# A change to a kernel

A Trainium2 kernel in Tile. Each change is traced through the code before it is run; then its result is given, and at the end why.

## The inputs

From the reference program:

~~~python
D_MODEL = 1024
BATCH = 1
SEQ = 256
DEPTH = 2
CHUNK = 64
Q_BLOCK = 128
HEAD_DIM = 64
FOX_HEADS = 8
FOX_DIM = FOX_HEADS * HEAD_DIM
GLA_HEADS = 4
GLA_DK = 64
GLA_DV = 128
GLA_QK = GLA_HEADS * GLA_DK
GLA_V = GLA_HEADS * GLA_DV
GLA_RANK = 16
GLA_TAU = 16.0
MIX_WIDTH = FOX_DIM + GLA_V
IN_COLS = 3 * FOX_DIM + FOX_HEADS + 2 * GLA_QK + 2 * GLA_V + GLA_RANK
S5_GROUP = 16
S5_GROUPS = D_MODEL // S5_GROUP
S5_STATE = 64
D_FF = 2816
N_EXPERTS = 8
TOP_K = 2
EXPERT_FF = 2816
N_EVEN = (DEPTH + 1) // 2
N_ODD = DEPTH // 2
EPS = 1e-6
N_MIXERS = 2
D_PLE = 256
RMS_EPS = 1e-6
SSD_EXPAND = 2
SSD_D_INNER = SSD_EXPAND * D_MODEL
SSD_HEAD_DIM = 64
SSD_HEADS = SSD_D_INNER // SSD_HEAD_DIM
SSD_GROUPS = 8
SSD_D_STATE = 128
SSD_CONV = 5
SSD_CHUNK = 128
SSD_BC = SSD_GROUPS * SSD_D_STATE
SSD_CONV_DIM = SSD_D_INNER + 4 * SSD_BC
SSD_IN_DIM = SSD_D_INNER + SSD_CONV_DIM + 2 * SSD_HEADS
GRID_W = 64
NA_HEAD_DIM = 64
NA_HEADS = D_MODEL // NA_HEAD_DIM
NA_WIN_ROWS = 8
def setup_inputs(seed=0):
    out = dict(first_inputs(seed))
    for name, value in second_inputs(seed + 1).items():
        if name != "x":
            out[name + "_2"] = value
    return out
def setup_inputs(seed=0):
    import zlib
    import numpy as np
    out = dict(_drawn_inputs(seed))
    spreads = {}
    factors = {'e_gla_b2': 8.0,
     'e_gla_norm': 3.807,
     'o_norm_mix': 6.099,
     'o_mod_mix_b': 3.305,
     'o_lam_re': 64.0,
     'o_log_dt': 2.887,
     'o_b_re': 3.283,
     'o_c_re': 2.778,
     'o_c_im': 3.23,
     'ffn1_norm_2': 4.876,
     'mix_norm_2': 2.843,
     'ffn2_norm_2': 7.508,
     'ple_norm_2': 58.613,
     'ple_post_norm_2': 44.857,
     'ssd_d_2': 64.0,
     'ssd_norm_2': 3.977,
     'na_q_norm_2': 28.363,
     'na_k_norm_2': 28.62,
     'na_rpb_2': 64.0,
     'ssd_conv_b_2': 5.815}
    for name, (base, spread) in spreads.items():
        noise = np.random.default_rng([zlib.crc32(name.encode()), seed]).standard_normal(out[name].shape)
        drawn = base * np.exp(spread * noise) if base else spread * noise
        out[name] = __import__('jax').numpy.asarray(drawn.astype(out[name].dtype))
    for name, factor in factors.items():
        out[name] = (out[name] * factor).astype(out[name].dtype)
    return out
~~~

## The kernel

This version passes the check below. Parts that the changes do not touch are left out, as marked.

~~~python
import math
from contextlib import ExitStack, nullcontext
import numpy as np
import concourse.bacc as bacc
import concourse.bass as bass
import concourse.tile as tile
from concourse import mybir
F32 = mybir.dt.float32
FR = mybir.dt.float32r
I32 = mybir.dt.int32
U8 = mybir.dt.uint8
U32 = mybir.dt.uint32
AF = mybir.ActivationFunctionType
OP = mybir.AluOpType
AX = mybir.AxisListType
T = 256
D = 1024
KD = 8
FF = 2816
SEG = 256
NSEG = FF // SEG
# ... lines 22 to 27 stand in the diff
        ("gla_b2", "e_gla_b2", 2), ("final", "final_norm", 8), ("dskip", "o_d_skip", 8), ("b_omix", "o_mod_mix_b", 24),
        ("b_offn", "o_mod_ffn_b", 24), ("n_f1", "ffn1_norm_2", 16), ("n_mix", "mix_norm_2", 16), ("n_f2", "ffn2_norm_2", 16),
        ("n_ple", "ple_norm_2", 16), ("ple_post", "ple_post_norm_2", 16), ("conv_b", "ssd_conv_b_2", 48),
        ("ssd_norm", "ssd_norm_2", 16), ("conv_w", "ssd_conv_w_2", 240), ("ssd_d", None, 16), ("q_norm", None, 1),
        ("k_norm", None, 1), ("dt_bias", None, 1), ("a_log", None, 1), ("fox_fb", None, 1)]
NVEC = sum(n for _, _, n in VECS)
def lay_out(inp):
    inp = {k: np.asarray(v) for k, v in inp.items()}
    def part(w, k=None):
        return w.reshape(-1, 128, w.shape[-1]).transpose(1, 0, 2)
    def cut(w, ranges):
        return np.stack([part(np.concatenate([w[:, a:b] for a, b in r], 1)) for r in ranges])
    def every(w, width=256):
        return cut(w, [[(a, a + width)] for a in range(0, w.shape[1], width)])
    def tok(w, c0):
        return np.stack([part(w[s * 512:(s + 1) * 512, c0:c0 + 512]) for s in range(2)])
    f = np.float32
    o = {}
    o["x"] = part(inp["x"][0].T)
    special = {"ssd_d": np.repeat(inp["ssd_d_2"][0], 64), "q_norm": np.tile(inp["na_q_norm_2"][0], 2),
               "k_norm": np.tile(inp["na_k_norm_2"][0], 2)}
    for n, key in (("dt_bias", "ssd_dt_bias_2"), ("a_log", "ssd_a_log_2")):
        special[n] = np.concatenate([inp[key].reshape(-1), np.zeros(64, f)])
    fb = special["fox_fb"] = np.zeros(128, f)
    fb[0:8] = fb[32:40] = inp["e_fox_fb"][0]
    o["vecs"] = np.concatenate([(inp[key].reshape(-1) if key else special[n]).reshape(-1, 128).T for n, key, _ in VECS], 1)
# ... lines 54 to 58 left out
    o["e_fv"], o["e_gv"] = tok(w, 1024), tok(w, 2056)
    ws = np.zeros((D, 80), f)
# ... lines 61 to 66 left out
    for n in ("o_exp_gate", "o_exp_up"):
        o[n] = np.stack([every(w) for w in inp[n][0]])
    for n in ("ffn1_w_gu_2", "ffn2_w_gu_2", "ple_w_gate_2"):
        o[n] = np.stack([every(w) for w in inp[n]])
# ... lines 71 to 75 left out
    o["s5_lam"] = np.stack([pair(inp["o_lam_re"][0])[..., 0], pair(inp["o_lam_im"][0])[..., 0],
                            pair(np.repeat(inp["o_log_dt"][0][:, None], 64, 1))[..., 0]], 1)
    o["s5_b"] = np.stack([pair(inp["o_b_re"][0]), pair(inp["o_b_im"][0])], 1)
    o["s5_c"] = np.stack([pair(inp[n][0].transpose(0, 2, 1)) for n in ("o_c_re", "o_c_im")], 1)
    o["ple_p"] = np.stack([part(p[0].T) for p in inp["p_2"]])
# ... lines 81 to 88 left out
    o["na_qkv"] = np.stack([tok(w, c0 + 512 * half) for half in range(2) for c0 in (0, 1024, 2048)])
    dr = np.stack([np.arange(-2, 4), np.arange(-3, 3)]) + 7
    dc = np.clip(np.arange(64)[None, :] - np.arange(64)[:, None] + 15, 0, 30)
    rp = inp["na_rpb_2"][0][:, dr][:, :, :, dc]
    o["na_bias"] = rp.transpose(1, 3, 0, 2, 4).reshape(128, 16, 6, 64)
    return {k: np.ascontiguousarray(v) for k, v in o.items()}
# ... lines 95 to 98 left out
class Stream:
# ... lines 100 to 121 left out
    def _load(self, i):
# ... lines 123 to 139 left out
        off = 0
        for ap in self.plan[i][1]:
            _, k, c = ap.shape
            nc.sync.dma_start(t[:, off:off + k * c].rearrange("p (k c) -> p k c", c=c), ap)
            off += k * c
        assert off <= self.size
        self.raw[i] = (t, off)
    def _views(self, i, tiles):
        out, off = [], 0
        for ap in self.plan[i][1]:
            _, k, c = ap.shape
            out.append(tuple(t[:, off:off + k * c].rearrange("p (k c) -> p k c", c=c) for t in tiles))
            off += k * c
        return out
    def _prep(self, i):
# ... lines 155 to 167 left out
        for c in range(0, n, m):
            cs = slice(c, c + m)
            with self.K.tc.high_priority(offset=SPLIT_ORDER[k0]) if k0 in SPLIT_ORDER else nullcontext():
                nc.scalar.activation(hi[:, cs], t[:, cs], AF.Copy)
                nc.vector.tensor_sub(lo[:, cs], t[:, cs], f32(hi[:, cs]))
# ... lines 173 to 201 left out
class Kernel:
    def __init__(self, tc, A, ctx):
# ... lines 204 to 207 left out
        self.const = self.pool(tc.tile_pool(name="const", bufs=1))
# ... lines 209 to 226 left out
    def split(self, hi, lo, src):
        self.nc.scalar.activation(hi, src, AF.Copy)
        self.nc.vector.tensor_sub(lo, src, f32(hi))
    def stt(self, out, in0, scalar, in1, op0, op1):
        self.nc.vector.scalar_tensor_tensor(out, in0, scalar, in1, op0=op0, op1=op1)
    def setup(self):
        nc, const = self.nc, self.const
        self.x = const.tile([128, KD, T], F32, name="x")
        jp = const.tile([128, 128], I32, name="jp")
        nc.gpsimd.iota(jp, pattern=[[1, 128]], base=0, channel_multiplier=-1)
        self.ident = const.tile([128, 128], F32, name="ident")
        nc.vector.tensor_scalar(self.ident, jp, 0.0, None, op0=OP.is_equal)
        self.ones = const.tile([128, 128], F32, name="ones")
        nc.vector.memset(self.ones, 1.0)
        self.jp = jp
# ... lines 242 to 252 left out
    def silu_row(self):
        nc = self.nc
        self.srow = self.one.tile([128, D], F32, name="srow")
        nc.sync.dma_start(self.srow, self.A["c_row"].to_broadcast([128, D]))
# ... lines 257 to 264 left out
    def mod_plan(self, name, norm, part, pe):
# ... lines 266 to 269 left out
        def bias_of(c, src):
            o = out[:, 2 * c:2 * c + 2]
            bc = bias[:, part * 8 + 2 * c:part * 8 + 2 * c + 2]
            if part == 1:
                self.stt(o, src, 1.0, bc, OP.add, OP.add)
                nc.vector.tensor_mul(o, o, self.v["n_" + norm][:, 2 * c:2 * c + 2])
            else:
                nc.vector.tensor_add(o, src, bc)
        def on_pe(c):
            def fn(raw):
# ... lines 280 to 285 left out
                nc.scalar.activation(acc, b[:, 0:256], AF.Copy)
# ... lines 287 to 320 left out
    def sq_add(self, p, src, ss, gain=None, last=3):
        nc = self.nc
        sq = self.act.tile([128, 2, T], F32, name="sq", bufs=2)
        if gain is None:
            nc.scalar.activation(sq, src, AF.Square)
        else:
            for j in range(2):
                nc.scalar.activation(sq[:, j, :], src[:, j, :], AF.Square, scale=gain[:, j:j + 1])
# ... lines 329 to 338 left out
    def part_split(self, p, g):
        nc = self.nc
        for d in (2 * p, 2 * p + 1):
            nc.scalar.activation(self.hh[:, d, :], self.x[:, d, :], AF.Copy, scale=g[:, d:d + 1])
        for d in (2 * p, 2 * p + 1):
            self.stt(self.hl[:, d, :], self.x[:, d, :], g[:, d:d + 1], f32(self.hh[:, d, :]), OP.mult, OP.subtract)
    def rstd_from(self, v, r):
# ... lines 346 to 349 left out
        if n <= 8:
            nc.gpsimd.tensor_tensor(r, v, self.mhalf.to_broadcast([128, n]), op=OP.pow)
# ... lines 352 to 357 left out
        self.stt(r, m, 1.5, r, OP.add, OP.mult)
    def col_sums(self, out, ss):
        n = len(ss) - 1
        for i, t in enumerate(ss[1:] + ss[:1]):
# ... lines 362 to 387 left out
    def mod_norm(self, norm, row=None, pre=None):
# ... lines 389 to 395 left out
        if pre is not None:
            R = self.act.tile([128, T], F32, name="rstd", bufs=2)
            nc.vector.tensor_copy(R, row)
            for p in range(4):
                t = pre[:, 2 * p:2 * p + 2, :]
                nc.gpsimd.tensor_mul(t, t, R[:, None, :].to_broadcast([128, 2, T]))
                for d in (2 * p, 2 * p + 1):
                    nc.scalar.activation(self.hh[:, d, :], pre[:, d, :], AF.Identity, bias=sh[:, d:d + 1])
                for d in (2 * p, 2 * p + 1):
                    self.stt(self.hl[:, d, :], pre[:, d, :], sh[:, d:d + 1], f32(self.hh[:, d, :]), OP.add, OP.subtract)
            return
        for d in range(KD):
            t = self.one.tile([128, T], F32, name="mn", bufs=2)
            self.stt(t, self.x[:, d, :], a[:, d:d + 1], row, OP.mult, OP.mult)
            nc.scalar.activation(self.hh[:, d, :], t, AF.Identity, bias=sh[:, d:d + 1])
            self.stt(self.hl[:, d, :], t, sh[:, d:d + 1], f32(self.hh[:, d, :]), OP.add, OP.subtract)
    def h(self, k):
        return self.hh[:, k, :], self.hl[:, k, :]
    def proj(self, keys, evac, k_outer=False, K=KD, act=None):
# ... lines 415 to 431 left out
        for i, key in enumerate(keys):
# ... lines 433 to 438 left out
    def proj_tok(self, keys, evac, act=None, per=4, mid=None):
# ... lines 440 to 442 left out
        for s, key in enumerate(keys):
            w = self.W.take(key)
            for a in range(2):
                for k in range(per):
                    kk = s * per + k
                    h = act(kk)
                    hs = (h[0][:, a * 128:(a + 1) * 128], h[1][:, a * 128:(a + 1) * 128])
                    self.mm3(banks[a], hs, (w[0][:, k, :], w[1][:, k, :]), kk == 0, kk == n * per - 1)
# ... lines 451 to 478 left out
    def resid_const(self, p, acc, c):
        xs = self.x[:, 2 * p:2 * p + 2, :]
        self.stt(xs, acc, c, xs, OP.mult, OP.add)
    def resid_add(self, p, acc):
        xs = self.x[:, 2 * p:2 * p + 2, :]
        self.nc.vector.tensor_add(xs, xs, acc)
    def resid_gate(self, p, acc, g):
        for i in range(2):
            d = 2 * p + i
            self.stt(self.x[:, d, :], acc[:, i, :], g[:, d:d + 1], self.x[:, d, :], OP.mult, OP.add)
# ... lines 489 to 502 left out
    def ffn(self, key, tail, fold, end=None, mid=None):
# ... lines 504 to 507 left out
        with self.tc.tile_pool(name="ffn", bufs=1) as pool:
            def evac(s, bs):
                bg, bu = [b.rearrange("p (a t) -> p a t", a=2) for b in bs]
                g = pool.tile([128, 2, T], F32, name="gu", bufs=2)
                if fold:
                    u = pool.tile([128, 2, T], F32, name="up", bufs=2)
                    r = st['r'][:, None, :].to_broadcast([128, 2, T])
# ... lines 515 to 559 left out
    def even_plan(self):
# ... lines 561 to 565 left out
        for i, n in enumerate(("gq", "gk", "fq0", "fq1", "fk0", "fk1")):
# ... lines 567 to 579 left out
    def even_consts(self, pool, tmp):
        nc, A = self.nc, self.A
        E = self.E = {}
        E["fb"] = self.v["fox_fb"][:40, :]
        w2 = pool.tile([80, 256], F32, name="w2")
        nc.gpsimd.dma_start(w2[64:80, :], A["e_gla_w2"])
        E["w2"] = w2
# ... lines 587 to 597 left out
        E["hmf"], E["L"], E["R"] = hmf, L, R
        cm = pool.tile([128, T], F32, name="cmask")
        nc.gpsimd.memset(cm[:, 0:128], 0.0)
        nc.vector.tensor_scalar(cm[:, 128:256], self.jp, 0.0, NEG, op0=OP.is_gt, op1=OP.mult)
        E["cm"] = cm
# ... lines 603 to 605 left out
        E["go"] = go
# ... lines 607 to 614 left out
        for i, sh in enumerate((6, 5, 4, 3, 2, 1, 0)):
# ... lines 616 to 618 left out
            v.tensor_scalar(b, self.jp, 0.0, None, op0=OP.is_gt)
            v.tensor_scalar(a, a, 1.0, None, op0=OP.is_equal)
            v.tensor_tensor(lm[:, i, :], a, b, op=OP.mult)
        v.tensor_scalar(lm[:, 7, :], self.jp, 0.0, None, op0=OP.is_equal)
        E["lm"] = lm
    def log_sigmoid(self, out, x, t, scale):
        nc = self.nc
        self.stt(t, x, -1.0, x, OP.mult, OP.max)
# ... lines 627 to 629 left out
        self.stt(out, t, -scale, out, OP.mult, OP.add)
    def even_mixer(self, pool, tail):
        nc, tc, E = self.nc, self.tc, self.E
# ... lines 633 to 638 left out
        nc.scalar.activation(glr[64:80, :], bs[64:80, :T], AF.Copy)
        lf = pool.tile([40, T], F32, name="lf")
        nc.vector.tensor_scalar(lf, bs[0:40, :T], E["fb"][:, 0:1], None, op0=OP.add)
# ... lines 642 to 653 left out
        self.proj([("e", "gq")], lambda i, b: nc.scalar.activation(gq, v2(b), AF.Copy, scale=0.125))
        self.proj([("e", "gk")], lambda i, b: nc.vector.tensor_copy(gk, v2(b)))
        b = self.bank("acc")
        for a in range(2):
            self.mm(b[:, a * T:(a + 1) * T], E["w2"][64:80, a * 128:(a + 1) * 128], glr[64:80, :], start=a == 0)
# ... lines 659 to 664 left out
        for a in range(2):
            nc.vector.tensor_tensor_scan(bc[:, a, :], E["go"], la[:, a, :], 0.0, op0=OP.mult, op1=OP.add)
        self.log_sigmoid(lf, lf, pool.tile([40, T], F32, name="lft", tag="gG", bufs=2), 1.0)
        cum = pool.tile([40, T], F32, name="cum")
        nc.vector.tensor_tensor_scan(cum, self.ones[:40, 0:1].to_broadcast([40, T]), lf, 0.0, op0=OP.mult, op1=OP.add)
        nc.vector.tensor_copy(E["L"][0:8, :], cum[0:8, :])
        def q_evac(half):
            def f(i, b):
                for j in range(2):
                    for s in range(2):
                        nc.scalar.activation(fqz[s * 64:(s + 1) * 64, 4 * half + 2 * j + s, :], b[s * 64:(s + 1) * 64, j * T:(j + 1) * T],
                                             AF.Copy, scale=0.125)
# ... lines 677 to 683 left out
        def decay(m):
# ... lines 685 to 687 left out
            nc.vector.tensor_sub(gvw, bv, bv[:, :, m - 1:m].to_broadcast([128, T // m, 2 * m]))
            self.stt(G, G, -1.0, G, OP.mult, OP.min)
            nc.scalar.activation(G, G, AF.Exp)
            return G
        def q_heads(dst, G):
            for s in range(2):
                r = slice(s * 64, (s + 1) * 64)
                d = dst[r].rearrange("p (a s) t -> p a s t", s=2)[:, :, s, :]
                if G is None:
                    nc.scalar.activation(d, gq[r], AF.Copy)
# ... lines 698 to 828 left out
        oc = pool.tile([128, 4, T], F32, name="goc", tag="gqz1")
# ... lines 830 to 886 left out
    def poly_trig(self, pool, th, sn, vs):
# ... lines 888 to 896 left out
        for i, c in enumerate((c1, c2, c3)):
            self.stt(y, k, -c, th if i == 0 else y, OP.mult, OP.add)
# ... lines 899 to 902 left out
        for n, sg in ((7, -1), (5, 1), (3, -1)):
            self.stt(p, p, sg / f(n), z, OP.add, OP.mult)
        self.stt(sn, p, 1.0, y, OP.add, OP.mult)
        v.tensor_scalar(p, z, 1.0 / f(10), None, op0=OP.mult)
        for n, sg in ((8, -1), (6, 1), (4, -1), (2, 1)):
            self.stt(p, p, sg / f(n), z, OP.add, OP.mult)
        v.tensor_copy(vs, p)
        for _ in range(2):
            self.stt(p, vs, -1.0, self.one32, OP.mult, OP.add)
            v.tensor_mul(vs, sn, sn)
            v.tensor_scalar(vs, vs, 2.0, None, op0=OP.mult)
            self.stt(sn, sn, 2.0, p, OP.mult, OP.mult)
    def s5_tables(self, pool, rot, tmp):
        nc, A = self.nc, self.A
        v = nc.vector
        S = self.S = {}
# ... lines 919 to 952 left out
        cs, c2, s2 = t("s_cs"), t("s_c2"), t("s_s2")
        v.tensor_scalar(cs, vs, -1.0, 1.0, op0=OP.mult, op1=OP.add)
        v.tensor_mul(x, sn, sn)
        v.tensor_scalar(c2, x, -2.0, 1.0, op0=OP.mult, op1=OP.add)
        self.stt(s2, sn, 2.0, cs, OP.mult, OP.mult)
# ... lines 958 to 962 left out
        def cmul(pr_, pi_, xr, xi, cr, ci, neg=False):
            shape = [128, 8, 4, 16]
            pr_, pi_, xr, xi = [w if len(w.shape) == 4 else w.rearrange("p (d q) k -> p d q k", d=8) for w in (pr_, pi_, xr, xi)]
            cr, ci = [w.rearrange("p (d q) -> p d q", d=8)[:, :, :, None].to_broadcast(shape) for w in (cr, ci)]
            fs = (g.tensor_add, g.tensor_sub) if neg else (g.tensor_sub, g.tensor_add)
            for o, p, q, f in ((pr_, (xr, cr), (xi, ci), fs[0]), (pi_, (xi, cr), (xr, ci), fs[1])):
# ... lines 969 to 980 left out
        nc.scalar.activation(Co[:, 1], Co[:, 1], AF.Copy, scale=-1.0)
        cmul(Co[:, 2], Co[:, 3], Co[:, 0], Co[:, 1], ar, ai, neg=True)
        n = 2
        while n < 128:
# ... lines 985 to 992 left out
            for q0 in range(0, 32, nq):
                qs = slice(q0, q0 + nq)
                cb, sb = cn[:, qs, None].to_broadcast([128, nq, n]), sn_[:, qs, None].to_broadcast([128, nq, n])
                for out, w, z, f in ((C, cb, sb, g.tensor_sub), (N, sb, cb, g.tensor_add)):
# ... lines 997 to 1001 left out
    def s5_mixer(self, pool, tail):
        nc, S = self.nc, self.S
# ... lines 1004 to 1016 left out
        def weights(d):
            qs = slice(4 * d, 4 * d + 4)
            CX = cx[d % 2]
            for s in range(2):
                rs = slice(64 * s, 64 * s + 64)
                act.activation(zz[rs, :, :, :, s, :].rearrange("p i q j k -> p (i q j) k"), S["B"][rs, d].rearrange("p i q j k -> p (i q j) k"), AF.Copy)
                act.activation(zb[rs, :, :, s, :].rearrange("p i q k -> p (i q) k"), S["B"][rs, d, :, :, 1, :].rearrange("p i q k -> p (i q) k"), AF.Copy)
                act.activation(CX[rs, 0:4, :, s, :], S["Co"][rs, :, qs, :], AF.Copy)
                act.activation(CX[rs, 4:6, :, s, :], S["Co"][rs, 0:4:2, qs, :], AF.Copy, scale=-1.0)
# ... lines 1026 to 1030 left out
            act.activation(LT, b.rearrange("p (i s) -> p i s", i=4), AF.Copy)
# ... lines 1032 to 1035 left out
            for r in range(4):
                q = 2 * (r % 2) + r // 2
                rs, ws = slice(32 * r, 32 * r + 32), slice(32 * q, 32 * q + 32)
                act.activation(K0[rs, rs], b[ws, ws], AF.Copy)
            w[d] = LT, CX.rearrange("p i q g k -> p i (q g k)"), K0
        def inputs(d, ub):
            u = pool.tile([128, 2, 128], F32, name="u", bufs=2)
            act.activation(u, eo(ub), AF.Copy)
            us = pool.tile([128, 2, 128], F32, name="us", bufs=2)
            for r in range(4):
                for j in range(2):
                    o = 64 * (r // 2) + 32 * j
                    act.activation(us[o:o + 32, r % 2, :], u[32 * r:32 * r + 32, j, :], AF.Copy)
            st[d], st[d, "s"] = u, us
        def states(d, half):
# ... lines 1051 to 1053 left out
            rs = slice(64 * half, 64 * half + 64)
            for q in range(2):
                for i in range(2):
                    self.mm(bv[:, q, i, :], LT[rs, 2 * i + q, :], st[d, "s"][rs, q, :], q == 0 and i == 0)
            q0 = 4 * d + half
            bc = lambda t: t[:, q0:q0 + 3:2, None, :].to_broadcast([128, 2, 2, 128])
# ... lines 1060 to 1066 left out
            for q in range(2):
                for i in range(2):
                    v.tensor_tensor_scan(x[:, q, i, :], S["rho"][:, q0 + 2 * q:q0 + 2 * q + 1].to_broadcast([128, 128]), t1[:, q, i, :], 0.0,
# ... lines 1070 to 1074 left out
        def outputs(d, half):
# ... lines 1076 to 1081 left out
            for n, (x, i, c) in enumerate(st.pop((d, half))):
                for q in range(2):
                    r = 2 * half + q
                    rs, ws = slice(32 * r, 32 * r + 32), slice(32 * (2 * q + half), 32 * (2 * q + half) + 32)
                    self.mm(y[rs, 1, :], CX[:, c, ws], x[:, q, i, :], False, n == 3)
                    self.mm(y[rs, 0, 1:128], CX[:, c + 2 if c < 2 else 5, ws], x[:, q, i, 0:127], False, n == 3)
# ... lines 1088 to 1092 left out
            self.stt(eo(yd), u, self.v["dskip"][:, d:d + 1], y, OP.mult, OP.add)
            act.activation(t, yd, AF.Square)
            act.activation(t, t, AF.Copy, scale=0.044715, bias=1.0)
# ... lines 1096 to 1138 left out
    def moe_plan(self):
        A = self.A
        def src(name, e, s):
            def f():
                i = bass.ds(self.moe_ids()[e], 1) if e else slice(0, 1)
# ... lines 1144 to 1147 left out
        for e in range(8):
            for s in range(NSEG + 1):
                if s < NSEG:
                    self.W.add(("m", e, 'g', s), src("o_exp_gate", e, s))
                    self.W.add(("m", e, 'u', s), src("o_exp_up", e, s))
                if s:
                    self.W.add(("m", e, 'd', s - 1), src("o_exp_down", e, s - 1))
# ... lines 1155 to 1164 left out
    def moe_route(self, pool, tmp):
# ... lines 1166 to 1200 left out
        for a in range(2):
            v.tensor_scalar(gate[:, a, :], oh[:, a, 0, :], g[:, a, 0:1], None, op0=OP.mult)
            self.stt(gate[:, a, :], oh[:, a, 1, :], g[:, a, 1:2], gate[:, a, :], OP.mult, OP.add)
        tri = tmp.tile([128, 128], F32, name="tri")
        v.tensor_scalar(tri, self.jp, 0.0, None, op0=OP.is_gt)
# ... lines 1206 to 1211 left out
        self.stt(pos, b[:, 0:16].rearrange("p (a e) -> p a e", a=2), 4096.0, asn, OP.add, OP.mult)
# ... lines 1213 to 1216 left out
        v.tensor_scalar(u8, cnt, 128.5, None, op0=OP.is_gt)
        v.memset(u8[:, 0:1], 0.0)
        v.tensor_tensor_scan(no, self.ones[:, 0:1].to_broadcast([128, 8]), u8, 0.0, op0=OP.mult, op1=OP.add)
        self.stt(star, no, 1.0, u8, OP.is_equal, OP.mult)
        self.stt(star[:, 7:8], no[:, 7:8], 0.0, star[:, 7:8], OP.is_equal, OP.add)
        v.tensor_scalar(no, star, -1.0, 1.0, op0=OP.mult, op1=OP.add)
        def turns(x, n, name):
            o, w = pool.tile([128, n, 8], F32, name=name), tmp.tile([128, n, 8], F32, name="w" + name)
            bc = lambda t: t[:, None, :].to_broadcast([128, n, 8])
# ... lines 1226 to 1228 left out
            v.tensor_mul(w[:, :, 0:7], x[:, :, 7:8].to_broadcast([128, n, 7]), bc(star)[:, :, 0:7])
# ... lines 1230 to 1240 left out
        for i, src in enumerate((hh, hl)):
            for a in range(2):
                for half in range(2):
                    b = self.bank("acc")
                    for j in range(4):
                        self.tr(b[:, j * 128:(j + 1) * 128], f32(src[:, 4 * half + j, a * 128:(a + 1) * 128]))
# ... lines 1247 to 1249 left out
                    else:
                        nc.scalar.activation(o, b, AF.Copy)
# ... lines 1252 to 1260 left out
        v.tensor_scalar(ip, self.jp, 31, None, op0=OP.bitwise_and)
# ... lines 1262 to 1268 left out
    def moe_beyond(self, pool):
# ... lines 1270 to 1274 left out
        v.tensor_tensor(ov, cnt, cap, op=OP.is_gt)
        v.tensor_tensor_scan(od, self.ones[:, 0:1].to_broadcast([128, 8]), ov, 0.0, op0=OP.mult, op1=OP.add)
# ... lines 1277 to 1280 left out
        v.tensor_sub(rel, pos, cap[:, None, :].to_broadcast([128, 2, 8]))
        for i in range(3):
            self.stt(w, od, float(i + 1), ov, OP.is_equal, OP.mult)
# ... lines 1284 to 1298 left out
    def moe_select_one(self, pool, P, out, e, which, tag, slot="slot"):
# ... lines 1300 to 1308 left out
        S = pool.tile([128, T], FR, name="mS" + tag, bufs=2 * n)
        nc.scalar.activation(S, b[:, :T], AF.Copy)
# ... lines 1311 to 1328 left out
    def moe_gather_one(self, P, hg, k):
# ... lines 1330 to 1337 left out
        for e in range(ne):
            src = b[:, :2 * n].rearrange("p (i e s) -> p i e s", i=2, e=ne)[:, :, e, :]
            if e:
                nc.vector.tensor_copy(hg[e][:, k], src)
            else:
                nc.scalar.activation(hg[e][:, k], src, AF.Copy)
    def moe_extra(self, pool):
        nc, M = self.nc, self.M
        P, ((S, gs),) = self.moe_select(pool, [(M["pos"][:, :, 7], M["gate"][:, :, 7])], "x", "slotx")
        Sx = pool.tile([128, 2, T], F32, name="mSxc")
        for c in range(2):
            nc.scalar.activation(Sx[:, c, :], f32(S), AF.Copy, scale=M["par"][:, c:c + 1])
# ... lines 1350 to 1356 left out
        nc.scalar.activation(hx, b[:, :256].rearrange("p (k s) -> p k s", k=KD), AF.Copy)
        st = {}
        def gu(i, s):
            def f(raw):
# ... lines 1361 to 1370 left out
                nc.scalar.activation(sx[0:64], b[64:128], AF.Copy)
                nc.vector.tensor_add(sx[0:64], sx[0:64], b[0:64])
                nc.scalar.activation(sy, sx[32:64], AF.Copy)
# ... lines 1374 to 1393 left out
        for s in range(NSEG):
            for i, n in enumerate("gu"):
                self.W.also["m", 7, n, s] = gu(i, s)
            self.W.also["m", 7, 'd', s] = down(s)
        def end():
            yx = pool.tile([128, 512], F32, name="msx", bufs=1)
            nc.scalar.activation(yx, st["y"], AF.Copy, scale=gs[:, 0:1])
            return lambda d: (yx[:, (d % 4) * 128:(d % 4 + 1) * 128], Sx[:, d // 4, :])
        return end
    def moe_block(self, pool, hg, S, gs, take, done, tag, extra=None, between={}):
# ... lines 1404 to 1408 left out
        def gu(s):
            b = self.bank("pj")
            for i, n in enumerate("gu"):
# ... lines 1412 to 1425 left out
        def down(s):
            w = take('d', s)
            mh, ml = m.pop(s)
            for j in range(2):
                for c in range(2):
                    cs = slice(c * 512, (c + 1) * 512)
                    self.mm3(y[c], (mh[:, j, :], ml[:, j, :]), (w[0][:, j, cs], w[1][:, j, cs]), s == 0 and j == 0, s == NSEG - 1 and j == 1)
# ... lines 1433 to 1442 left out
        for c in range(2):
            nc.scalar.activation(yh[:, c, :], y[c], AF.Copy, scale=gs[:, 0:1])
            self.stt(yl[:, c, :], y[c], gs[:, 0:1], f32(yh[:, c, :]), OP.mult, OP.subtract)
        g = self.mod["offn", 2]
        ex = extra() if extra else None
        def back(p):
            b = self.bank("acc")
            for i in range(2):
                d = 2 * p + i
                for part, yy in enumerate((yh, yl)):
# ... lines 1453 to 1457 left out
    def moe(self, pool):
# ... lines 1459 to 1461 left out
        def prep(q):
# ... lines 1463 to 1469 left out
            def gather(k):
                if not k:
                    sel.update(zip(es, out))
                    st["hg"] = self.moe_slots(pool, 2, "")
                    hgs.update(zip(es, st["hg"]))
# ... lines 1475 to 1479 left out
        for e in range(8):
            if e == 1:
                self.moe_beyond(M["pool"])
            parts = {s: [f] for s, f in enumerate(back)}
            if e % 2 == 1 and e + 1 < 8:
                for s, f in enumerate(prep(e // 2 + 1)):
# ... lines 1486 to 1519 left out
    def final_fold(self):
# ... lines 1521 to 1540 left out
        def end():
# ... lines 1542 to 1560 left out
            def later():
                for d in range(KD):
                    self.stt(self.x[:, d, :], self.x[:, d, :], gf[:, d:d + 1], R1, OP.mult, OP.mult)
            return r2, R, later
        return end
    def ssd_plan(self):
        A, W = self.A, self.W
        W.add(("ssd", "dt"), A["ssd_dt"])
        for g in range(8):
            for i, n in enumerate("xfbz"):
                W.add(("ssd", n, g), A["ssd_cols"][4 * g + i])
        self.down_plan(("ssd", "o"), A["ssd_w_out_2"][0], 16)
    def ssd_consts(self, pool):
# ... lines 1574 to 1581 stand in the diff
        na = S["na"] = pool.tile([64, 32], F32, name="sna")[:, 0:1]
        nc.scalar.activation(na, self.v["a_log"][:64, :], AF.Exp)
        nc.vector.tensor_scalar(na, na, -1.0, None, op0=OP.mult)
        S["cz"] = {}
        for n, k in (("x", 2), ("f", 1), ("b", 1)):
            for i in range(k):
                z = S["cz"][n, i] = pool.tile([128, 2, T + 4], F32, name=f"cz{n}{i}")
                nc.gpsimd.memset(z[:, :, 0:2], 0.0)
                nc.gpsimd.memset(z[:, :, T + 2:T + 4], 0.0)
    def ssd_dt(self, pool, b, r):
        nc, S = self.nc, self.S
# ... lines 1593 to 1597 left out
        self.stt(e, x, -1.0, x, OP.mult, OP.max)
# ... lines 1599 to 1604 left out
        for n in (15, 13, 11, 9, 7, 5, 3):
            self.stt(p, p, 2.0 / n, s2, OP.add, OP.mult)
        self.stt(p, p, 2.0, s, OP.add, OP.mult)
        dt = e
        self.stt(dt, x, 0.0, p, OP.max, OP.add)
        dta, cum = s, x
        v.tensor_scalar(dta, dt, S["na"], None, op0=OP.mult)
        v.tensor_tensor_scan(cum[0:32, :], S["go"][0:32, :], dta[0:32, :], 0.0, op0=OP.mult, op1=OP.add)
        v.tensor_tensor_scan(cum[32:64, ::-1], S["go"][32:64, :], dta[32:64, ::-1], 0.0, op0=OP.mult, op1=OP.add)
        S["dram"] = self.dram.tile([64, T], F32, name="cumd")
        nc.gpsimd.dma_start(S["dram"], cum)
        v.tensor_scalar(dt, dt, 1e-37, None, op0=OP.max)
        nc.scalar.activation(dt, dt, AF.Ln)
# ... lines 1618 to 1649 stand in the diff
        nc, S = self.nc, self.S
        v = nc.vector
        v2 = lambda b: b.rearrange("p (a t) -> p a t", a=2)
        ssy = self.sums("ssb")
        yh, yl = pool.tile([128, 16, T], FR, name="yh"), pool.tile([128, 16, T], FR, name="yl")
        st, D_ = {}, {}
        conv_t = {"x": lambda g: (2 * g, 2 * g + 1), "f": lambda g: (16 + g, 24 + g), "b": lambda g: (32 + g, 40 + g)}
        def conv(n, g, b):
            z = S["cz"][n, g % 2 if n == "x" else 0]
            v.tensor_mul(z[:, :, 2:T + 2], v2(b), st["r"][:, None, :].to_broadcast([128, 2, T]))
            c = pool.tile([128, 2, T], F32, name="cv" + n, bufs=2)
            cw, cb = self.v["conv_w"], self.v["conv_b"]
            tl = conv_t[n](g)
            for j in range(2):
                nc.scalar.activation(c[:, j, :], z[:, j, 0:T], AF.Identity, scale=cw[:, tl[j]:tl[j] + 1], bias=cb[:, tl[j]:tl[j] + 1])
# ... lines 1665 to 1676 stand in the diff
        def gate(g, b):
            z = pool.tile([128, 2, T], F32, name="sz", bufs=2)
            v.tensor_mul(z, v2(b), st["r"][:, None, :].to_broadcast([128, 2, T]))
            nc.scalar.activation(z, z, AF.Silu)
            D_["z", g] = z
        def scan(g, tag="acc"):
            E = D_.pop(("E", g))
            xs, fb, bb, sz = [D_.pop((n, g)) for n in "xfbz"]
            b = self.bank(tag)
            for c in range(2):
                for j in range(2):
                    self.tr(b[:, c * 256 + j * 128:c * 256 + (j + 1) * 128], xs[:, j, c * 128:(c + 1) * 128])
            xd = pool.tile([128, 2, 4, 64], F32, name="xd", bufs=2)
            with self.tc.high_priority(offset=100):
                nc.scalar.activation(xd, b.rearrange("p (c h e) -> p c h e", c=2, h=4), AF.Copy)
            for r, bc in enumerate((fb, bb)):
                b = self.bank(tag)
# ... lines 1694 to 1703 stand in the diff
            yb = self.bank(tag)
            jobs = ((0, 0, 0, 256, 0), (0, 1, 128, 256, 2), (1, 1, 0, 256, 1), (1, 0, 0, 128, 0))
            for n, (r, c, t0, t1, i) in enumerate(jobs):
                for h in range(4):
                    o = yb[64 * (h % 2):64 * (h % 2) + 64, (h // 2) * T:(h // 2 + 1) * T]
                    self.mm(o[:, t0:t1], xd[:, c, h, :], E[r][:, h].rearrange("p i t -> p (i t)")[:, i * 128:i * 128 + t1 - t0],
                            n == 0 and h < 2, n == 3)
# ... lines 1711 to 1717 stand in the diff
                nc.scalar.activation(yh[:, d, :], sz[:, j, :], AF.Copy, scale=gn[:, d:d + 1])
                self.stt(yl[:, d, :], sz[:, j, :], gn[:, d:d + 1], f32(yh[:, d, :]), OP.mult, OP.subtract)
            self.sq_add(g, sz, ssy, last=7)
        w0, w1 = self.W.take(("ssd", "dt")), self.W.take(("ssd", "x", 0))
        b0, b1 = self.bank("pj"), self.bank("pj")
        for k in range(KD):
            self.mm3(b0[:64, :T], (w0[0][:, k, :], w0[1][:, k, :]), self.h(k), k == 0, k == KD - 1)
            for j in range(2):
                js = slice(j * 128, (j + 1) * 128)
                self.mm3(b1[:, j * T:(j + 1) * T], (w1[0][:, k, js], w1[1][:, k, js]), self.h(k), j == 0 and k == 0, k == KD - 1)
        st["r"] = self.norm_end()[1]
        self.W.done(("ssd", "dt"), ("ssd", "x", 0))
        self.ssd_dt(pool, b0, st["r"])
        conv("x", 0, b1)
        for g in range(8):
            for n in "xfb":
                if (n, g) != ("x", 0):
# ... lines 1735 to 1744 stand in the diff
            v.tensor_mul(t, acc, row["r"][:, None, :].to_broadcast([128, 2, T]))
            xs = self.x[:, 2 * p:2 * p + 2, :]
            v.tensor_add(xs, xs, t)
            tail(p)
        dn = self.Down(self, ("ssd", "o"), 16, t2)
        scan(7, "pj")
        scan_out(7, "pj")
# ... lines 1752 to 1755 left out
    def na_plan(self):
        A, W = self.A, self.W
        for half in range(2):
            for i, n in enumerate("qkv"):
# ... lines 1760 to 1762 left out
    def na_consts(self, pool, tmp):
# ... lines 1764 to 1777 left out
        v.tensor_scalar(m, d, 0.0, NEG, op0=OP.is_lt, op1=OP.mult)
        v.tensor_scalar(u, d, 15.0, NEG, op0=OP.is_gt, op1=OP.mult)
        v.tensor_add(m, m, u)
        def bias(quarter):
            hs = slice(4 * quarter, 4 * quarter + 4)
            nc.gpsimd.dma_start(bt[:, hs], A["na_bias"][:, hs])
            for h in range(4 * quarter, 4 * quarter + 4):
                nc.gpsimd.tensor_add(bt[:, h], bt[:, h], m[:, None, :].to_broadcast([128, 6, 64]))
# ... lines 1786 to 1788 left out
    def na(self, pool, tail):
# ... lines 1790 to 1800 left out
        def qk(half, i):
            def f(a, b):
                t = raw[half, i, a] = pool.tile([128, 512], F32, name="nqk", bufs=4)
                sq = pool.tile([128, 512], F32, name="nsq", bufs=1)
                nc.scalar.activation(t, b, AF.Copy, scale=rc["r"][:, a:a + 1])
# ... lines 1806 to 1811 left out
        def vproj(half):
            def f(a, b):
                nc.scalar.activation(vt[half][:, a, :], b, AF.Copy, scale=rc["r"][:, a:a + 1])
            self.proj_tok(keys("v", half), f)
        def qk_norm(half):
# ... lines 1817 to 1820 left out
            for i in range(2):
                for a in range(2):
                    t = raw.pop((half, i, a))
                    rr = r[:, (2 * i + a) * 8:(2 * i + a + 1) * 8][:, :, None].to_broadcast([128, 8, 64])
# ... lines 1825 to 1829 left out
                    ts = slice(a * 128, (a + 1) * 128)
                    bv = b.rearrange("p (j t) -> p j t", j=4)
                    if i == 0:
                        for s in range(2):
                            rs = slice(64 * s, 64 * s + 64)
                            o = qz[half][rs].rearrange("p (j s) t -> p j s t", s=2)[:, :, s, ts]
                            nc.scalar.activation(o, bv[rs], AF.Copy, scale=N["qg"][rs, :])
# ... lines 1837 to 1853 left out
        def pv(h, P, ob, tag):
# ... lines 1855 to 1860 left out
            if h % 2:
                nc.scalar.activation(pt, b.rearrange("p (s t) -> p s t", s=2), AF.Copy)
# ... lines 1863 to 1869 left out
        def quarter(qd, tags, between=()):
# ... lines 1871 to 1889 left out
            v.tensor_mul(o, ob.rearrange("p (a h e) -> p a h e", a=2, h=4), ri[:, :, :, None].to_broadcast([128, 2, 4, 64]))
# ... lines 1891 to 1930 left out
    def embed(self, i, pool, name):
# ... lines 1932 to 1936 left out
        for p in range(4):
            b = self.bank("pj")
            for j in range(2):
                d = 2 * p + j
                for k in range(2):
                    ds = slice(d * 128, (d + 1) * 128)
                    self.mm3(b[:, j * T:(j + 1) * T], (w[0][:, k, ds], w[1][:, k, ds]), (ph[:, k, :], pl[:, k, :]), j == 0 and k == 0, k == 1)
            nc.scalar.activation(t[:, 2 * p:2 * p + 2, :], b.rearrange("p (a t) -> p a t", a=2), AF.Copy)
        nc.gpsimd.dma_start(o, t)
        self.W.done(("pp", i))
    def embed_norm(self, i, pool):
# ... lines 1948 to 1955 left out
        for d in range(KD):
            self.stt(pp[:, d, :], pp[:, d, :], post[:, d:d + 1], r, OP.mult, OP.mult)
        return pp
    def ple(self, i, pool, pp, hs, tail):
        nc = self.nc
        st = {}
        act = lambda k: (hs[0][:, k, :], hs[1][:, k, :])
        def evac(p, b):
# ... lines 1964 to 1966 left out
            nc.vector.tensor_mul(t, b.rearrange("p (a t) -> p a t", a=2), st["r"][:, None, :].to_broadcast([128, 2, T]))
            nc.scalar.activation(t, t, AF.Sigmoid)
            nc.vector.tensor_mul(t, t, pp[:, 2 * p:2 * p + 2, :])
            xs = self.x[:, 2 * p:2 * p + 2, :]
            nc.vector.tensor_add(xs, xs, t)
# ... lines 1972 to 1976 left out
    def build(self, out, units):
# ... lines 1978 to 1983 left out
        nxt = dict(zip(units, units[1:] + ["out"]))
        gains = {"f1": "n_f1", "ssd": "n_mix", "na": "n_mix", "f2": "n_f2", "ple": "n_ple"}
        mods = {"even": "emix", "effn": "effn", "s5": "omix", "moe": "offn"}
        def prep(u, p):
# ... lines 1988 to 1990 left out
            if u in mods:
# ... lines 1992 to 1994 left out
                if u == "moe" and u != first:
                    if p == 0:
                        self.xa = self.s5p.tile([128, KD, T], F32, name="yg")
                    for d in (2 * p, 2 * p + 1):
                        nc.scalar.activation(self.xa[:, d, :], self.x[:, d, :], AF.Copy, scale=self.mod["offn", 1][:, d:d + 1])
# ... lines 2000 to 2081 left out
        for n, u in enumerate(units):
# ... lines 2083 to 2094 left out
            elif u == "effn":
# ... lines 2096 to 2101 left out
                with tc.tile_pool(name="s5t", bufs=1) as st:
# ... lines 2103 to 2105 left out
            elif u == "s5":
                if u == first:
                    self.s5c = es.enter_context(tc.tile_pool(name="s5c", bufs=1))
                    self.s5r = rx.enter_context(tc.tile_pool(name="s5r", bufs=1, side="right"))
                    with tc.tile_pool(name="s5t", bufs=1) as st:
# ... lines 2111 to 2174 left out
def kernel(**inputs):
# ... lines 2176 to 2186 left out
    got = np.asarray(r.results[0]["out_0_dram"])
    return np.ascontiguousarray(got.transpose(1, 0, 2).reshape(D, T).T)[None]
~~~

## The check

Each version is built for the chip and then run in the instruction-level simulator with its race detector on. The run must end, and the outputs must be finite and agree with the reference within bounds. A version can fail by a data race, a semaphore race, a deadlock, NaN or inf, wrong values, a read of memory that it has not written, or a refusal by the build. The simulator fills memory that was never written with NaN and refuses most reads of bytes that still belong to an earlier tile. Tile gives a tile its slot at its first write; tiles of one tag take their slots in the order in which the code first writes them, while other ready work may be reordered; a deadlock over slots is found when the kernel is built.

## Change 1, to the kernel above

~~~diff
--- before.py
+++ after.py
@@ -22,6 +22,7 @@
 MID = 3
 EPS = 1e-6
 NEG = -1e30
+LOGMAX = 88.722
 SPLIT_ORDER = {"s": -30, "f1_0": -100, "e": -200, "f2_0": 50}
 VECS = [("c", "c", 8), ("n_emix", "e_norm_mix", 8), ("b_emix", "e_mod_mix_b", 24), ("n_effn", "e_norm_ffn", 8),
         ("b_effn", "e_mod_ffn_b", 24), ("n_omix", "o_norm_mix", 8), ("n_offn", "o_norm_ffn", 8), ("gla_norm", "e_gla_norm", 1),
@@ -1574,8 +1575,8 @@
         nc = self.nc
         S = self.S = {}
         S["mask"] = [pool.tile([128, 128], F32, name=f"smask{i}") for i in range(2)]
-        for m, op in zip(S["mask"], (OP.is_lt, OP.is_gt)):
-            nc.vector.tensor_scalar(m, self.jp, 0.0, NEG, op0=op, op1=OP.mult)
+        for m, op in zip(S["mask"], (OP.is_ge, OP.is_le)):
+            nc.vector.tensor_scalar(m, self.jp, 0.0, None, op0=op)
         go = S["go"] = pool.tile([64, T], F32, name="sgo")
         nc.gpsimd.memset(go, 1.0)
         nc.gpsimd.memset(go.rearrange("p (c i) -> p c i", i=128)[:, :, 0:1], 0.0)
@@ -1618,32 +1619,26 @@
         off = s2[:, 0:128]
         for o, c, l in ((0, 0, 127), (32, 1, 128)):
             rs, cs = slice(o, o + 32), slice(c * 128, (c + 1) * 128)
-            self.stt(off[rs], dt[rs, cs], cum[rs, l:l + 1], cum[rs, cs], OP.add, OP.subtract)
+            self.stt(off[rs], cum[rs, cs], cum[rs, l:l + 1], dt[rs, cs], OP.subtract, OP.subtract)
         v.tensor_sub(p, cum, dt)
         b = self.bank("ms")
-        for i, src in enumerate((p[:, 0:128], p[:, 128:256], off)):
+        for i, src in enumerate((p[:, 0:128], off, p[:, 128:256])):
             self.tr(b[:, 64 * i:64 * (i + 1)], src)
         tok = S["tok"] = pool.tile([128, 3, 2, 32], F32, name="stok")
         v.tensor_copy(tok, b[:, :192].rearrange("p (i r h) -> p i r h", i=3, r=2))
     def ssd_decay(self, pool, g):
         nc, S = self.nc, self.S
-        cr = pool.tile([128, 2, 4, T], F32, name="crow", bufs=1)
         src = S["dram"].rearrange("(r h) t -> r h t", r=2)[:, 4 * g:4 * g + 4, :]
-        for r in range(2):
-            nc.sync.dma_start(cr[:, r], src[r][None].to_broadcast([128, 4, T]))
         out = []
         for r in range(2):
-            E = pool.tile([128, 4, 3, 128], F32, name="E", bufs=3)
-            hs = slice(4 * g, 4 * g + 4)
-            for c in range(2):
-                d = E[:, :, 2 * c, :]
-                cc = S["tok"][:, c, r, hs][:, :, None].to_broadcast([128, 4, 128])
-                nc.gpsimd.tensor_sub(d, cr[:, r, :, c * 128:(c + 1) * 128], cc)
-                nc.gpsimd.tensor_add(d, d, S["mask"][r][:, None, :].to_broadcast([128, 4, 128]))
-            oc = S["tok"][:, 2, r, hs][:, :, None].to_broadcast([128, 4, 128])
-            t = slice(128, 256) if r == 0 else slice(0, 128)
-            nc.gpsimd.tensor_add(E[:, :, 1, :], cr[:, r, :, t], oc)
+            E = pool.tile([128, 4, 3, 128], F32, name="E", bufs=4)
+            for i, n, t in ((0, 2, 0), (2, 1, 128)) if r == 0 else ((0, 1, 0), (1, 2, 0)):
+                nc.sync.dma_start(E[:, :, i:i + n, :].rearrange("p h i t -> p h (i t)"), src[r][None, :, t:t + n * 128].to_broadcast([128, 4, n * 128]))
             out.append(E)
+        for r, E in enumerate(out):
+            cc = S["tok"][:, :, r, 4 * g:4 * g + 4].rearrange("p i h -> p h i")
+            nc.vector.tensor_sub(E, E, cc[:, :, :, None].to_broadcast([128, 4, 3, 128]))
+            nc.vector.tensor_scalar(E[:, :, 0::2, :], E[:, :, 0::2, :], LOGMAX, None, op0=OP.min)
             nc.scalar.activation(E, E, AF.Exp)
         return out
     def ssd(self, pool, tail):
@@ -1665,12 +1660,7 @@
             for k in range(1, 5):
                 for j in range(2):
                     w = cw[:, 48 * k + tl[j]:48 * k + tl[j] + 1]
-                    if n == "x" and j:
-                        t = pool.tile([128, T], F32, name="cvt", bufs=1)
-                        nc.gpsimd.tensor_mul(t, z[:, j, k:k + T], w.to_broadcast([128, T]))
-                        nc.gpsimd.tensor_add(c[:, j], c[:, j], t)
-                    else:
-                        self.stt(c[:, j, :], z[:, j, k:k + T], w, c[:, j, :], OP.mult, OP.add)
+                    self.stt(c[:, j, :], z[:, j, k:k + T], w, c[:, j, :], OP.mult, OP.add)
             with self.tc.high_priority(offset=-100) if n == "x" else nullcontext():
                 nc.scalar.activation(c, c, AF.Silu)
             D_[n, g] = c
@@ -1694,10 +1684,13 @@
                 c0, c1 = slice(0, 128), slice(128, 256)
                 for i, (s, t) in enumerate(((c0, c0), (c0, c1) if r == 0 else (c1, c0), (c1, c1))):
                     self.mm(b[:, i * 128:(i + 1) * 128], bc[:, 0, s], bc[:, 1, t], i == 0, i == 2)
-                cb = b[:, None, 0:384].to_broadcast([128, 4, 384])
+                cb = pool.tile([128, 3, 128], F32, name="scb", bufs=2)
+                b = b[:, 0:384].rearrange("p (i t) -> p i t", i=3)
                 e = E[r].rearrange("p h i t -> p h (i t)")
                 with self.tc.high_priority(offset=100):
-                    v.tensor_mul(e, e, cb)
+                    v.tensor_mul(cb[:, 0::2], b[:, 0::2], S["mask"][r][:, None, :].to_broadcast([128, 2, 128]))
+                    nc.scalar.activation(cb[:, 1], b[:, 1], AF.Copy)
+                    v.tensor_mul(e, e, cb.rearrange("p i t -> p (i t)")[:, None, :].to_broadcast([128, 4, 384]))
             D_["s", g] = E, xs, xd, sz
         def scan_out(g, tag="acc"):
             E, xs, xd, sz = D_.pop(("s", g))
@@ -1711,7 +1704,7 @@
             for j in range(2):
                 d = 2 * g + j
                 self.stt(xs[:, j, :], xs[:, j, :], self.v["ssd_d"][:, d:d + 1], yb[:, j * T:(j + 1) * T], OP.mult, OP.add)
-            nc.gpsimd.tensor_mul(sz, sz, xs)
+            v.tensor_mul(sz, sz, xs)
             gn = self.v["ssd_norm"]
             for j in range(2):
                 d = 2 * g + j
@@ -1735,10 +1728,11 @@
                     self.proj([("ssd", n, g)], lambda i, b: conv(n, g, b))
                 if n == "f" and g:
                     scan(g - 1)
+                if n == "x":
+                    D_["E", g] = self.ssd_decay(pool, g)
             self.proj([("ssd", "z", g)], lambda i, b: gate(g, b))
             if g:
                 scan_out(g - 1)
-            D_["E", g] = self.ssd_decay(pool, g)
         row = {}
         def t2(p, acc):
             t = pool.tile([128, 2, T], F32, name="ot", tag="xd", bufs=2)
~~~

### Trace

1. The diff, hunk by hunk.
 - `LOGMAX = 88.722`, a new constant.
 - `S["mask"]`: two [128,128] tiles change from additive 0/NEG to 0/1, with `is_ge` and `is_le`.
 - `ssd_dt`: `off` changes sign, and the transposes change from (c0, c1, off) to (c0, off, c1) in bank `ms` and in `tok`.
 - `ssd_decay`: `crow` goes. `E` has 4 bufs and is filled by DMAs on sync, then takes one vector subtract, one clamp of i = 0 and 2, and the Exp.
 - `conv`: `cvt` and the gpsimd branch go, and the taps k=1 to 4 all use `stt`.
 - `scan`: new tile `scb` [128,3,128], bufs=2, filled from the bank by vector and scalar, then multiplied into `e`.
 - `scan_out`: `sz*xs` moves to vector.
 - The group loop: `ssd_decay(g)` moves from the end of trip g to just after the x projection of trip g.

2. Mask sense. `jp` comes from `iota(jp, pattern=[[1, 128]], base=0, channel_multiplier=-1)`, so it is column minus partition. In `scan`, `self.mm(b[...], bc[:, 0, s], bc[:, 1, t], ...)` puts source s on partitions and target t on columns.
 - Old forward: NEG where t-s < 0. New forward: 1 where t-s >= 0, the complement.
 - Old backward: NEG where t-s > 0. New backward: 1 where t-s <= 0, the complement.
 - Int32 input with scalar 0.0 and a comparison into F32 is the form of `v.tensor_scalar(tri, self.jp, 0.0, None, op0=OP.is_gt)`. Closed.

3. Sign and order of `off`. `stt(out, in0, scalar, in1, op0, op1)` gives (in0 op0 scalar) op1 in1, so new `off` = cum[s] - cum[l] - ln dt[s]. The old one was ln dt + cum[l] - cum[s]. The use changes from add to subtract, so the sign matches. Rows 0:32 and 32:64 are both written before the transpose of all 64. All operands start on the same partition, 0 or 32. `tok` index 0 is p of chunk 0, 1 is `off`, 2 is p of chunk 1. The bank still holds 192 columns. Closed.

4. Do the DMA slices give each i the right targets?
 - r=0: (0,2,0) fills i=0,1 with t=0:256, so i=0 has chunk 0 and i=1 has chunk 1. (2,1,128) fills i=2 with 128:256. The old code used `slice(128, 256) if r == 0` for i=1. Match.
 - r=1: (0,1,0) fills i=0 with 0:128. (1,2,0) fills i=1 with 0:128 and i=2 with 128:256. The old i=1 was `slice(0, 128)`. Match.
 All three blocks are covered, so no NaN is left. The destination is partition, h step 384, then a contiguous run of 256 or 128. The source is step 0 over 128 partitions, h step 256, then the run. Shapes are [128,4,256] or [128,4,128] on both sides. Only the source repeats, which the Trainium skill's DMA page allows. The partition is dim 0, and the destination stays in its row. Closed.

5. Who wrote the DRAM rows? `nc.gpsimd.dma_start(S["dram"], cum)` in `ssd_dt`, called before the group loop. The DRAM tile is tracked, so the sync read waits for it. Trip 0 now reads straight after `conv("x", 0, b1)`, still later in the code. `tok` is also complete in `ssd_dt`.

6. The vector operands. `S["tok"][:, :, r, 4g:4g+4]` is [128,3,4], rearranged to [128,4,3], then broadcast to [128,4,3,128]: free steps 1, 64, 0. That is three free dims, and `E` has three or fewer. `E[:, :, 0::2, :]` has steps 384, 256, 1 with counts 4, 2, 128. All of it is F32 in SBUF and exactly in place, so input and output coincide element for element.

7. Can Exp overflow? For masked entries cum[t]-cum[s]+ln dt can be large and positive.
 - Blocks 0 and 2 are clamped at 88.722. ln of the largest fp32 is about 88.7228, so exp is about 3.400e38 against 3.4028e38, a margin of about 8e-4 relative. The Trainium skill's ScalarE page gives exp up to 187 ULP computed over [-10,10], about 2e-5. Likely finite.
 - Block 1 is not clamped. r=0: cum[t] <= 0, and cum[127]-cum[s] <= 0, since `na` is -exp and dt before the log is nonnegative. The exponent is at most ln dt. r=1 is alike, with cum running backward and reset at 255 and 127. Finite.
 - Valid entries of the diagonal blocks are also at most ln dt, so the clamp leaves them alone.

8. Does the masked part become 0? `v.tensor_mul(cb[:, 0::2], b[:, 0::2], mask)` makes 0 first, then e*cb is at most 3.4e38 * 0 = 0. The finite clamp is what prevents inf*0. If the product order were e*b and then the mask, it could overflow, but the code masks b first. Block 1 gets b unmasked, as before, by the scalar copy.

9. `scb` coverage and banks. i=0,2 come from vector and i=1 from scalar, so all 384 columns are written before the broadcast read. Both engines read one PSUM bank. The Trainium skill's PSUM page makes read with read a collision, so an order is needed. Tile puts same-bank accesses of two engines in a tensor in order, and `b` is a view of the same bank tile. The vector product has one PSUM input. The final product has two SBUF inputs from partition 0. Closed.

10. Slots of `E`, by trips.
 - g=0: decay(0) takes two slots.
 - g=1: x projection, then decay(1) takes the other two. After f, scan(0) multiplies E(0), and scan_out(0) at the end of the trip reads it last.
 - g=2: decay(2) takes the slots of E(0), whose last readers come earlier in the code. E(1) is still live for scan(1).
 - g=7: decay(7) reuses E(5). scan(7,"pj") pops ("E", 7), set in trip 7.
 At most four are live, against bufs=4. Could a sync DMA waiting for a slot block the weight loads that the releasing readers need? The readers of E(g-2) need the weights of trips up to g-1, which are asked for earlier, and stream prefetch is independent ready work that may be placed first. No cycle shows. The prefetch lines are left out.

11. `scb` slots: two per scan, each released by its own `v.tensor_mul(e, e, ...)`. Its inputs `E[r]` do not need another `scb`. In scan(g-1), E(g-1) was made in the trip before. No cycle.

12. Space per partition: `crow` -2*4*256*4 = -8192, `E` +4*3*128*4 = +6144, `cvt` -1024, `scb` +2*3*128*4 = +3072. The sum is 0 bytes, so the pool does not grow.

13. Taps and `sz`. `stt` with z, w [128,1] and c computes the same sum as the removed multiply and add. `c` begins with the k=0 activation. `v.tensor_mul(sz, sz, xs)` follows the `stt` that writes xs, and the squares and gains read it afterwards. `jobs` still indexes E by i=0..1, 2, 1..2, 0, consistent with step 4.

14. Nothing found fails. The riskiest new access is the Exp over the unmasked diagonal, closed by the `LOGMAX` clamp together with the 0/1 mask applied to `b` before it meets `e`. Next is the fourth `E` buffer with the earlier decay, closed by the count in step 10 and the zero sum of step 12. What remains is the left-out stream code and its ordering on sync. The forecast is that the version passes.

Verdict before the run: it passes the check (chance of passing: 88 in 100).

### Result

The version passed the check. It also gave the right result on a Trainium2 chip.

## Why change 1 passed

A near version produced NaN or inf:

~~~text
NonfiniteError: dt.float32@E_21925_set:[[1536, 128], [1, 1536]]_acted has 6023 nonfinite elements, 3.063456217447917%
~~~

From that version to this one:

~~~diff
--- before.py
+++ after.py
@@ -23,5 +23,5 @@
 EPS = 1e-6
 NEG = -1e30
-FMAX = float(np.finfo(np.float32).max)
+LOGMAX = 88.722
 SPLIT_ORDER = {"s": -30, "f1_0": -100, "e": -200, "f2_0": 50}
 VECS = [("c", "c", 8), ("n_emix", "e_norm_mix", 8), ("b_emix", "e_mod_mix_b", 24), ("n_effn", "e_norm_ffn", 8),
@@ -1639,4 +1639,5 @@
             cc = S["tok"][:, :, r, 4 * g:4 * g + 4].rearrange("p i h -> p h i")
             nc.vector.tensor_sub(E, E, cc[:, :, :, None].to_broadcast([128, 4, 3, 128]))
+            nc.vector.tensor_scalar(E[:, :, 0::2, :], E[:, :, 0::2, :], LOGMAX, None, op0=OP.min)
             nc.scalar.activation(E, E, AF.Exp)
         return out
@@ -1690,5 +1691,5 @@
                     v.tensor_mul(cb[:, 0::2], b[:, 0::2], S["mask"][r][:, None, :].to_broadcast([128, 2, 128]))
                     nc.scalar.activation(cb[:, 1], b[:, 1], AF.Copy)
-                    self.stt(e, e, FMAX, cb.rearrange("p i t -> p (i t)")[:, None, :].to_broadcast([128, 4, 384]), OP.min, OP.mult)
+                    v.tensor_mul(e, e, cb.rearrange("p i t -> p (i t)")[:, None, :].to_broadcast([128, 4, 384]))
             D_["s", g] = E, xs, xd, sz
         def scan_out(g, tag="acc"):
~~~

The riskiest place is the Exp over the diagonal blocks of `E`. The old code added `NEG` where the source lies on the wrong side of the target. The mask is now 0/1 and is applied only later, in `scan`, so on the forward side cum[t] - cum[s] + ln dt can be large and positive where t < s.

The clamp `nc.vector.tensor_scalar(E[:, :, 0::2, :], ..., LOGMAX, None, op0=OP.min)` keeps these entries at most 88.722. Exp then gives about 3.400e38, below 3.4028e38. In `scan` the mask makes `cb` 0 first, so the last `v.tensor_mul` gives 0 rather than inf * 0. Block 1 and the valid diagonal entries have exponents of at most ln dt, so they need no clamp and the clamp changes none of them.

The near version had no clamp before Exp and limited the value only later, with `FMAX` in the `stt`. Its message names `E`, 1536 = 4 * 3 * 128 per partition, with 6023 of 196608 elements nonfinite, 3.063 percent. Of the compute writes over all of `E`, the subtraction has finite inputs and the `stt` limits each value to `FMAX` before it multiplies, so the Exp is the write that makes an inf. The rule is the check's: nothing nonfinite out of an activation such as this Exp, even if a later `OP.min` would remove it. That rule comes from the message and the check's text. Whether the near version harms a chip is not run.

The trace in hindsight. Step 7 decided it: the clamp before Exp is what the near version lacked. The mask on `b` before the product, from step 8, is in both versions. Recounted: ln of the largest fp32 is about 88.7228, so the margin is about 8e-4 relative, against 187 ULP over [-10,10] or about 2.2e-5; the space sum -8192 + 6144 - 1024 + 3072 is 0; `E` holds at most four tiles against bufs=4.

Step 10's "No cycle shows" rested on the left-out prefetch lines, as it said, and step 9's bank order rested on Tile's same-bank tracking. The build and simulator pass settles the first for the build; the right result on the chip agrees with both.

To carry over. When an additive mask before an Exp becomes a multiplicative one after it, bound the masked exponents before the Exp and check that the bound leaves every kept entry alone, since this check refuses an inf even where a later min would remove it.
